# Rescheduling of GpSimd's per-group output assembly in the full (second-block) attention

A Trainium2 kernel in raw Bass, reviewed for correctness before it was run.

## The reference

~~~python
import math
import jax, jax.numpy as jnp
from jax import lax
import numpy as np
D_MODEL = 1024
BATCH = 1
SEQ = 1024
DEPTH = 1
ML_H = 4
ML_HD = D_MODEL // 8
ML_W = ML_H * ML_HD
ML_CONV = 4
ML_CHUNK = 64
ATT_H = 8
ATT_KV = 2
ATT_HD = 64
ATT_W = ATT_H * ATT_HD
WINDOW = 128
ATT_BLOCK = WINDOW
ROPE_THETA = 10000.0
MIX_W = ML_W + ATT_W
IN_COLS = 4 * ML_W + 2 * ML_H + ATT_W + 2 * ATT_KV * ATT_HD
D_FF = 2816
FFN_CONV = 3
N_MOD = 6
RMS_EPS = 1e-6
def rms_norm(x, g):
    xf = x.astype(jnp.float32)
    y = xf * lax.rsqrt(jnp.mean(xf * xf, axis=-1, keepdims=True) + RMS_EPS)
    return (y * g.astype(jnp.float32)).astype(x.dtype)
def causal_dwconv(x, w, b):
    k_len, ch = w.shape
    y = lax.conv_general_dilated(
        x, w[:, None, :].astype(x.dtype), window_strides=(1,),
        padding=((k_len - 1, 0),), dimension_numbers=("NWC", "WIO", "NWC"),
        feature_group_count=ch)
    return y + b.astype(x.dtype)
def rope(x, pos):
    half = x.shape[-1] // 2
    inv = ROPE_THETA ** (-jnp.arange(half, dtype=jnp.float32) / half)
    ang = pos.astype(jnp.float32)[:, None] * inv[None, :]
    cos = jnp.cos(ang)[None, :, None, :]
    sin = jnp.sin(ang)[None, :, None, :]
    xf = x.astype(jnp.float32)
    x1, x2 = xf[..., :half], xf[..., half:]
    return jnp.concatenate([x1 * cos - x2 * sin, x2 * cos + x1 * sin], axis=-1)
def sliding_window_attention(q, k, v, sinks):
    B, S, H, D = q.shape
    G = k.shape[2]
    R = H // G
    nb = S // ATT_BLOCK
    qb = q.reshape(B, nb, ATT_BLOCK, G, R, D)
    kb = k.reshape(B, nb, ATT_BLOCK, G, D)
    vb = v.reshape(B, nb, ATT_BLOCK, G, D)
    pad = ((0, 0), (1, 0), (0, 0), (0, 0), (0, 0))
    kband = jnp.concatenate([jnp.pad(kb, pad)[:, :-1], kb], axis=2)
    vband = jnp.concatenate([jnp.pad(vb, pad)[:, :-1], vb], axis=2)
    s = jnp.einsum('bnqgrd,bnkgd->bngrqk', qb, kband) * (1.0 / math.sqrt(D))
    qi = jnp.arange(ATT_BLOCK)[:, None] + ATT_BLOCK
    kj = jnp.arange(2 * ATT_BLOCK)[None, :]
    rel = qi - kj
    band = (rel >= 0) & (rel < WINDOW)
    kpos = jnp.arange(nb)[:, None, None] * ATT_BLOCK + kj[None] - ATT_BLOCK
    valid = band[None] & (kpos >= 0)
    s = jnp.where(valid[None, :, None, None], s, -jnp.inf)
    sk = sinks.astype(jnp.float32).reshape(G, R)[None, None, :, :, None, None]
    m = jnp.maximum(jnp.max(s, axis=-1, keepdims=True), sk)
    p = jnp.exp(s - m)
    denom = jnp.sum(p, axis=-1, keepdims=True) + jnp.exp(sk - m)
    p = p / denom
    o = jnp.einsum('bngrqk,bnkgd->bnqgrd', p, vband)
    return o.reshape(B, S, H, D)
def mlstm_chunkwise(q, k, v, i_pre, logf):
    B, S, H, D = q.shape
    L = ML_CHUNK
    nc = S // L
    to_c = lambda t: t.reshape(B, nc, L, H, D).transpose(1, 0, 3, 2, 4)
    to_cg = lambda t: t.reshape(B, nc, L, H).transpose(1, 0, 3, 2)
    causal = jnp.tril(jnp.ones((L, L), dtype=bool))
    def step(carry, xs):
        C, n, m = carry
        qc, kc, vc, ic, fc = xs
        b = jnp.cumsum(fc, axis=-1)
        dmat = jnp.where(causal, b[..., :, None] - b[..., None, :] + ic[..., None, :], -jnp.inf)
        m_inter = b + m[..., None]
        m_t = jnp.maximum(m_inter, jnp.max(dmat, axis=-1))
        w_inter = jnp.exp(m_inter - m_t)
        sqk = jnp.einsum('bhtd,bhsd->bhts', qc, kc) * jnp.exp(dmat - m_t[..., None])
        num = jnp.einsum('bhts,bhsd->bhtd', sqk, vc) + \
            w_inter[..., None] * jnp.einsum('bhvk,bhtk->bhtv', C, qc)
        den = jnp.sum(sqk, axis=-1) + w_inter * jnp.einsum('bhk,bhtk->bht', n, qc)
        h = num / jnp.maximum(jnp.abs(den), jnp.exp(-m_t))[..., None]
        b_last = b[..., -1]
        g = b_last[..., None] - b + ic
        m_new = jnp.maximum(b_last + m, jnp.max(g, axis=-1))
        decay = jnp.exp(b_last + m - m_new)
        ws = jnp.exp(g - m_new[..., None])
        C_new = decay[..., None, None] * C + jnp.einsum('bhsv,bhsk->bhvk', vc * ws[..., None], kc)
        n_new = decay[..., None] * n + jnp.einsum('bhs,bhsk->bhk', ws, kc)
        return (C_new, n_new, m_new), h
    init = (jnp.zeros((B, H, D, D), jnp.float32), jnp.zeros((B, H, D), jnp.float32),
            jnp.zeros((B, H), jnp.float32))
    _, hs = lax.scan(step, init, (to_c(q), to_c(k), to_c(v), to_cg(i_pre), to_cg(logf)))
    return hs.transpose(1, 0, 3, 2, 4).reshape(B, S, H, D)
def token_mixer(h, w_in, ml_conv_w, ml_conv_b, ml_i_b, ml_f_b, ml_norm_g,
                attn_sinks, attn_norm_g, w_out):
    B, S, _ = h.shape
    proj = h @ w_in
    cuts = [2 * ML_W, 3 * ML_W, 4 * ML_W, 4 * ML_W + 2 * ML_H, 4 * ML_W + 2 * ML_H + ATT_W]
    qk_ml, v_ml, o_ml, gates, q_at, kv_at = jnp.split(proj, cuts, axis=-1)
    qk_ml = jax.nn.silu(causal_dwconv(qk_ml, ml_conv_w, ml_conv_b)).astype(jnp.float32)
    q_ml = qk_ml[..., :ML_W].reshape(B, S, ML_H, ML_HD)
    k_ml = qk_ml[..., ML_W:].reshape(B, S, ML_H, ML_HD) * (1.0 / math.sqrt(ML_HD))
    v_ml = v_ml.astype(jnp.float32).reshape(B, S, ML_H, ML_HD)
    gates = gates.astype(jnp.float32)
    i_pre = gates[..., :ML_H] + ml_i_b.astype(jnp.float32)
    logf = jax.nn.log_sigmoid(gates[..., ML_H:] + ml_f_b.astype(jnp.float32))
    h_ml = mlstm_chunkwise(q_ml, k_ml, v_ml, i_pre, logf)
    h_ml = rms_norm(h_ml, ml_norm_g)
    h_ml = h_ml * jax.nn.sigmoid(o_ml.astype(jnp.float32).reshape(B, S, ML_H, ML_HD))
    h_ml = h_ml.reshape(B, S, ML_W).astype(h.dtype)
    pos = jnp.arange(S)
    q_at = rope(q_at.reshape(B, S, ATT_H, ATT_HD), pos)
    k_at = rope(kv_at[..., :ATT_KV * ATT_HD].reshape(B, S, ATT_KV, ATT_HD), pos)
    v_at = kv_at[..., ATT_KV * ATT_HD:].astype(jnp.float32).reshape(B, S, ATT_KV, ATT_HD)
    o_at = sliding_window_attention(q_at, k_at, v_at, attn_sinks).reshape(B, S, ATT_W)
    o_at = rms_norm(o_at, attn_norm_g).astype(h.dtype)
    return jnp.concatenate([h_ml, o_at], axis=-1) @ w_out
def conv_ffn(h, w_up, conv_w, conv_b, w_down):
    u = causal_dwconv(h @ w_up, conv_w, conv_b)
    g, val = u[..., :D_FF], u[..., D_FF:]
    return (jax.nn.gelu(g, approximate=True) * val) @ w_down
def first_inputs(seed: int = 0) -> dict:
    key = jax.random.key(seed)
    ks = jax.random.split(key, 24)
    f32 = jnp.float32
    nrm = lambda k, shp, s: jax.random.normal(k, shp, f32) * s
    gain = lambda k, shp: 1.0 + 0.05 * jax.random.normal(k, shp, f32)
    L = DEPTH
    f_bias = jnp.linspace(3.0, 6.0, ML_H, dtype=f32)[None, :] + nrm(ks[7], (L, ML_H), 0.1)
    return {
        "x": nrm(ks[0], (BATCH, SEQ, D_MODEL), 1.0),
        "c": nrm(ks[1], (BATCH, D_MODEL), 1.0),
        "w_ada": nrm(ks[2], (L, D_MODEL, N_MOD * D_MODEL), 0.5 * D_MODEL ** -0.5),
        "b_ada": nrm(ks[3], (L, N_MOD * D_MODEL), 0.02),
        "pre_mix_g": gain(ks[4], (L, D_MODEL)),
        "w_in": nrm(ks[5], (L, D_MODEL, IN_COLS), D_MODEL ** -0.5),
        "ml_conv_w": nrm(ks[6], (L, ML_CONV, 2 * ML_W), ML_CONV ** -0.5),
        "ml_conv_b": nrm(ks[8], (L, 2 * ML_W), 0.02),
        "ml_i_b": nrm(ks[9], (L, ML_H), 0.1),
        "ml_f_b": f_bias,
        "ml_norm_g": gain(ks[10], (L, ML_H, ML_HD)),
        "attn_sinks": nrm(ks[11], (L, ATT_H), 1.0),
        "attn_norm_g": gain(ks[12], (L, ATT_W)),
        "w_out": nrm(ks[13], (L, MIX_W, D_MODEL), MIX_W ** -0.5),
        "post_mix_g": gain(ks[14], (L, D_MODEL)),
        "pre_ffn_g": gain(ks[15], (L, D_MODEL)),
        "w_up": nrm(ks[16], (L, D_MODEL, 2 * D_FF), D_MODEL ** -0.5),
        "ffn_conv_w": nrm(ks[17], (L, FFN_CONV, 2 * D_FF), FFN_CONV ** -0.5),
        "ffn_conv_b": nrm(ks[18], (L, 2 * D_FF), 0.02),
        "w_down": nrm(ks[19], (L, D_FF, D_MODEL), D_FF ** -0.5),
        "post_ffn_g": gain(ks[20], (L, D_MODEL)),
    }
def first_block(x, c, w_ada, b_ada, pre_mix_g, w_in, ml_conv_w, ml_conv_b, ml_i_b,
              ml_f_b, ml_norm_g, attn_sinks, attn_norm_g, w_out, post_mix_g,
              pre_ffn_g, w_up, ffn_conv_w, ffn_conv_b, w_down, post_ffn_g):
    c_act = jax.nn.silu(c)
    for l in range(DEPTH):
        mod = c_act @ w_ada[l] + b_ada[l]
        sh1, sc1, g1, sh2, sc2, g2 = [t[:, None, :] for t in jnp.split(mod, N_MOD, axis=-1)]
        h = rms_norm(x, pre_mix_g[l]) * (1.0 + sc1) + sh1
        y = token_mixer(h, w_in[l], ml_conv_w[l], ml_conv_b[l], ml_i_b[l], ml_f_b[l],
                        ml_norm_g[l], attn_sinks[l], attn_norm_g[l], w_out[l])
        x = x + g1 * rms_norm(y, post_mix_g[l])
        h = rms_norm(x, pre_ffn_g[l]) * (1.0 + sc2) + sh2
        y = conv_ffn(h, w_up[l], ffn_conv_w[l], ffn_conv_b[l], w_down[l])
        x = x + g2 * rms_norm(y, post_ffn_g[l])
    return x
HEAD_DIM = 64
N_Q_HEADS = 8
N_KV_HEADS = 2
Q_PER_KV = N_Q_HEADS // N_KV_HEADS
ATTN_WIDTH = N_Q_HEADS * HEAD_DIM
KV_WIDTH = N_KV_HEADS * HEAD_DIM
ROPE_PAIRS = HEAD_DIM // 4
Q_BLOCK = 128
POOL_WINDOWS = (2, 4, 8, 16)
N_POOL_GROUPS = len(POOL_WINDOWS)
POOL_WIDTH = D_MODEL - ATTN_WIDTH
POOL_GROUP_DIM = POOL_WIDTH // N_POOL_GROUPS
MIX_WIDTH = ATTN_WIDTH + POOL_WIDTH
IN_WIDTH = ATTN_WIDTH + 2 * KV_WIDTH + POOL_WIDTH
D_FF_2 = ((8 * D_MODEL // 3 + 255) // 256) * 256
GRID_W = 64
EPS = 1e-6
def rmsnorm(x, g):
    xf = x.astype(jnp.float32)
    y = xf * lax.rsqrt(jnp.mean(xf * xf, axis=-1, keepdims=True) + EPS)
    return (y * g.astype(jnp.float32)).astype(x.dtype)
def rope_1d(x, ang):
    xf = x.astype(jnp.float32)
    x1, x2 = jnp.split(xf, 2, axis=-1)
    c = jnp.cos(ang)[None, :, None, :]
    s = jnp.sin(ang)[None, :, None, :]
    return jnp.concatenate([x1 * c - x2 * s, x2 * c + x1 * s], axis=-1).astype(x.dtype)
def axial_rope(x, ang_row, ang_col):
    xr, xc = jnp.split(x, 2, axis=-1)
    return jnp.concatenate([rope_1d(xr, ang_row), rope_1d(xc, ang_col)], axis=-1)
def attention_mixer(q, k, v, q_g, k_g, ang_row, ang_col):
    B, S, _ = q.shape
    q = q.reshape(B, S, N_Q_HEADS, HEAD_DIM)
    k = k.reshape(B, S, N_KV_HEADS, HEAD_DIM)
    v = v.reshape(B, S, N_KV_HEADS, HEAD_DIM)
    q = axial_rope(rmsnorm(q, q_g), ang_row, ang_col)
    k = axial_rope(rmsnorm(k, k_g), ang_row, ang_col)
    n_blk = S // Q_BLOCK
    qb = q.reshape(B, n_blk, Q_BLOCK, N_KV_HEADS, Q_PER_KV, HEAD_DIM).transpose(1, 0, 2, 3, 4, 5)
    scale = HEAD_DIM ** -0.5
    def block(qblk):
        s = jnp.einsum('bqkgd,bskd->bkgqs', qblk, k).astype(jnp.float32) * scale
        p = jax.nn.softmax(s, axis=-1)
        return jnp.einsum('bkgqs,bskd->bqkgd', p.astype(v.dtype), v)
    o = lax.map(block, qb)
    return o.transpose(1, 0, 2, 3, 4, 5).reshape(B, S, ATTN_WIDTH)
def pool_mixer(u, pool_w, pool_b, pool_scale):
    B, S, _ = u.shape
    ug = u.reshape(B, S, N_POOL_GROUPS, POOL_GROUP_DIM)
    uf = ug.astype(jnp.float32)
    csum = jnp.concatenate([jnp.zeros_like(uf[:, :1]), jnp.cumsum(uf, axis=1)], axis=1)
    t = jnp.arange(S)
    pooled = []
    for g, w in enumerate(POOL_WINDOWS):
        lo = jnp.clip(t - w // 2, 0, S)
        hi = jnp.clip(t - w // 2 + w, 0, S)
        cnt = (hi - lo).astype(jnp.float32)[None, :, None]
        cg = csum[:, :, g, :]
        mean = (cg[:, hi] - cg[:, lo]) / cnt
        pooled.append(mean - uf[:, :, g, :])
    pooled = jnp.stack(pooled, axis=1).astype(u.dtype)
    y = jnp.einsum('bgsc,gcd->bsgd', pooled, pool_w) + pool_b[None, None]
    return y.reshape(B, S, POOL_WIDTH) * pool_scale
def second_inputs(seed: int = 0) -> dict:
    key = jax.random.key(seed)
    ks = jax.random.split(key, 14)
    f32 = jnp.float32
    def nrm(k, shape, fan_in):
        return jax.random.normal(k, shape, f32) * fan_in ** -0.5
    def gain(k, shape):
        return 1.0 + 0.05 * jax.random.normal(k, shape, f32)
    res_scale = (2 * DEPTH) ** -0.5
    return {
        "x": jax.random.normal(ks[0], (BATCH, SEQ, D_MODEL), f32),
        "norm1_g": gain(ks[1], (DEPTH, D_MODEL)),
        "w_in": nrm(ks[2], (DEPTH, D_MODEL, IN_WIDTH), D_MODEL),
        "q_norm_g": gain(ks[3], (DEPTH, HEAD_DIM)),
        "k_norm_g": gain(ks[4], (DEPTH, HEAD_DIM)),
        "pool_w": nrm(ks[5], (DEPTH, N_POOL_GROUPS, POOL_GROUP_DIM, POOL_GROUP_DIM), POOL_GROUP_DIM),
        "pool_b": 0.02 * jax.random.normal(ks[6], (DEPTH, N_POOL_GROUPS, POOL_GROUP_DIM), f32),
        "pool_scale": gain(ks[7], (DEPTH, POOL_WIDTH)),
        "w_out": nrm(ks[8], (DEPTH, MIX_WIDTH, D_MODEL), MIX_WIDTH) * res_scale,
        "norm2_g": gain(ks[9], (DEPTH, D_MODEL)),
        "w_gate": nrm(ks[10], (DEPTH, D_MODEL, D_FF_2), D_MODEL),
        "w_up": nrm(ks[11], (DEPTH, D_MODEL, D_FF_2), D_MODEL),
        "w_down": nrm(ks[12], (DEPTH, D_FF_2, D_MODEL), D_FF_2) * res_scale,
    }
def second_block(x, norm1_g, w_in, q_norm_g, k_norm_g, pool_w, pool_b, pool_scale,
              w_out, norm2_g, w_gate, w_up, w_down):
    B, S, _ = x.shape
    rows = S // GRID_W
    row = jnp.repeat(jnp.arange(rows), GRID_W).astype(jnp.float32)
    col = (jnp.arange(S) % GRID_W).astype(jnp.float32)
    inv_freq = ROPE_THETA ** (-jnp.arange(ROPE_PAIRS, dtype=jnp.float32) / ROPE_PAIRS)
    ang_row = row[:, None] * inv_freq[None, :]
    ang_col = col[:, None] * inv_freq[None, :]
    splits = [ATTN_WIDTH, ATTN_WIDTH + KV_WIDTH, ATTN_WIDTH + 2 * KV_WIDTH]
    for l in range(DEPTH):
        h = rmsnorm(x, norm1_g[l])
        proj = h @ w_in[l]
        q, k, v, u = jnp.split(proj, splits, axis=-1)
        a = attention_mixer(q, k, v, q_norm_g[l], k_norm_g[l], ang_row, ang_col)
        p = pool_mixer(u, pool_w[l], pool_b[l], pool_scale[l])
        x = x + jnp.concatenate([a, p], axis=-1) @ w_out[l]
        h = rmsnorm(x, norm2_g[l])
        x = x + (jax.nn.silu(h @ w_gate[l]) * (h @ w_up[l])) @ w_down[l]
    return x
def setup_inputs(seed=0):
    out = dict(first_inputs(seed))
    for name, value in second_inputs(seed + 1).items():
        if name != "x":
            out[name + "_2"] = value
    return out
def reference(
    x, c, w_ada, b_ada, pre_mix_g, w_in, ml_conv_w, ml_conv_b, ml_i_b, ml_f_b, ml_norm_g,
    attn_sinks, attn_norm_g, w_out, post_mix_g, pre_ffn_g, w_up, ffn_conv_w, ffn_conv_b, w_down,
    post_ffn_g, norm1_g_2, w_in_2, q_norm_g_2, k_norm_g_2, pool_w_2, pool_b_2, pool_scale_2,
    w_out_2, norm2_g_2, w_gate_2, w_up_2, w_down_2,
):
    x = first_block(
        x, c, w_ada, b_ada, pre_mix_g, w_in, ml_conv_w, ml_conv_b, ml_i_b, ml_f_b, ml_norm_g,
        attn_sinks, attn_norm_g, w_out, post_mix_g, pre_ffn_g, w_up, ffn_conv_w, ffn_conv_b,
        w_down, post_ffn_g,
    )
    return second_block(
        x, norm1_g_2, w_in_2, q_norm_g_2, k_norm_g_2, pool_w_2, pool_b_2, pool_scale_2, w_out_2,
        norm2_g_2, w_gate_2, w_up_2, w_down_2,
    )
_drawn_inputs = setup_inputs
def setup_inputs(seed=0):
    import zlib
    import numpy as np
    out = dict(_drawn_inputs(seed))
    spreads = {}
    factors = {'pre_mix_g': 3.751,
     'ml_conv_b': 8.0,
     'ml_i_b': 200.0,
     'ml_norm_g': 7.46,
     'attn_sinks': 8.0,
     'attn_norm_g': 4.042,
     'post_mix_g': 3.787,
     'pre_ffn_g': 2.773,
     'ffn_conv_b': 6.994,
     'post_ffn_g': 3.962,
     'norm1_g_2': 2.774,
     'q_norm_g_2': 8.0,
     'k_norm_g_2': 8.0,
     'pool_b_2': 6.442,
     'pool_scale_2': 3.127,
     'norm2_g_2': 7.709}
    for name, (base, spread) in spreads.items():
        noise = np.random.default_rng([zlib.crc32(name.encode()), seed]).standard_normal(out[name].shape)
        drawn = base * np.exp(spread * noise) if base else spread * noise
        out[name] = __import__('jax').numpy.asarray(drawn.astype(out[name].dtype))
    for name, factor in factors.items():
        out[name] = (out[name] * factor).astype(out[name].dtype)
    return out
~~~

## The kernel before

This version passed the check below.

Parts that the change does not touch are left out, as marked.

~~~python
import math
from contextlib import ExitStack
import concourse.bass as bass
from concourse import mybir
F32 = mybir.dt.float32
F32R = mybir.dt.float32r
ALU = mybir.AluOpType
ACT = mybir.ActivationFunctionType
AX = mybir.AxisListType
P = 128
D = 1024
T = 1024
DK = D // P
NB = T // P
HALF = 512
FF = 2816
FT = FF // P
ML_H = 4
ML_W = ML_H * P
GATE_COL = 4 * ML_W
EPS = 1e-6
NEG = -1e30
SC = 0.125
RING = 4
RAW = 2
AHEAD = 2
T_IN = 0
N_IN = 22
T_OUT = T_IN + N_IN
T_FF = T_OUT + DK
# ... lines 31 to 34 left out
N_TILES = T_FF2 + 4
PAR_ROWS = [
# ... lines 37 to 42 left out
PAR = {}
# ... lines 44 to 47 left out
class At:
# ... lines 49 to 52 left out
    def val(self, mul=1, add=0):
        return self.off * mul + add if self.i is None else self.i * (self.per * mul) + (self.off * mul + add)
    def half(self, mul=1, add=0):
        return At(self.off // 2, self.i, self.per // 2).val(mul, add)
# ... lines 57 to 79 left out
def block_kernel(nc, a, out):
    ctx = ExitStack()
    with ctx:
        def sb(name, shape, dt=F32):
            return ctx.enter_context(nc.sbuf_tensor(name, shape, dt))
        sems, cleared = {}, []
        def sem(name):
            if name not in sems:
                sems[name] = cleared.pop() if cleared else ctx.enter_context(nc.semaphore(name))
# ... lines 89 to 108 left out
        with nc.sbuf_tensor("selF", [P, ML_H, P], F32) as select_rows, nc.sbuf_tensor("bandR", [P, 2, 2 * P], F32R) as bandR, \
             nc.sbuf_tensor("gateR", [P, 2, DK, 64], F32R) as gateR, nc.sbuf_tensor("gateF", [P, DK, 64], F32) as gateF:
# ... lines 111 to 114 left out
        with nc.sbuf_tensor("row_hi", [P, RING * D], F32) as row_hi:
            pass
        whi = sb("whi", [P, RING, D], F32R)
        with nc.sbuf_tensor("row_lo", [P, RING * D], F32) as row_lo:
            pass
        wlo = sb("wlo", [P, RING, D], F32R)
        with nc.sbuf_tensor("chunk_work", [P, DK * T], F32) as chunk_work:
            pass
        hhi = sb("hhi", [P, DK, T], F32R)
        with nc.sbuf_tensor("lead_work", [P, DK * T], F32) as lead_work:
# ... lines 125 to 127 left out
        FREE_KB = 71
        ATT_KB = 6
        with nc.sbuf_tensor("arena_lead", [P, (FREE_KB - 32 - ATT_KB) * 256], F32), \
             nc.sbuf_tensor("query_operand", [P, ATT_KB * 256], F32R) as att_r, \
             nc.sbuf_tensor("hid_hi", [P, 4, T], F32R) as hidhi, \
             nc.sbuf_tensor("hid_lo", [P, 4, T], F32R) as hidlo:
            pass
        with nc.sbuf_tensor("sum_hi", [P, DK, T], F32R) as sum_hi, nc.sbuf_tensor("sum_lo", [P, DK, T], F32R) as sum_lo:
# ... lines 136 to 145 left out
        ps = [ctx.enter_context(nc.psum_tensor(f"ps{i}", [P, T], F32)) for i in range(4)]
        up, down = ps[0:2], ps[2:4]
        quad = [up[0], up[1], down[0], down[1]]
        x_park = nc.dram_tensor("x_park", (P, DK, T), F32, kind="Internal").ap()
        spill = nc.dram_tensor("spill", (P, 6, T), F32, kind="Internal").ap()
        q_parts = nc.dram_tensor("query_parts", (P, NB, 4, 2, P), F32, kind="Internal").ap()
# ... lines 152 to 304 left out
        ADA_FIRST = 2
# ... lines 306 to 318 left out
        LN_EXP = "natural_log_exp_and_others"
        def coef_col(c, k):
            return coef[:, 8 * c + k:8 * c + k + 1]
        class Norm:
            def __init__(self, name, src, gain, shift, y=None, y_gain=None, x_in=None, x_back=None, given=None, park=True):
# ... lines 324 to 329 left out
                self.op_hi, self.op_lo = sem(name + "_hi"), sem(name + "_lo")
                self.rounds = 2 if y is not None else 1
                self.sums = [given] if y is None else [given, up[0][:, :]]
                self.rstd = [cbuf[:, 2, :], cbuf[:, 3, :]]
            def sp(self, sp):
                if self.park:
                    if self.y is not None:
                        sp.wait_ge(self.x_sum, DK)
                    sp.dma_start(x_park, self.src).then_inc(self.parked, 16)
# ... lines 339 to 342 left out
            def act(self, act):
# ... lines 344 to 353 left out
                for k in range(DK):
                    act.wait_ge(self.scaled, last * DK + k + 1)
                    if self.shift is None:
                        ins = nc.scalar.activation(hhi[:, k, :], cbuf[:, k % 2, :], ACT.Copy)
                    else:
# ... lines 359 to 369 left out
            def dve(self, dve):
                src, y, last = self.src, self.y, self.rounds - 1
                if y is not None:
                    dve.wait_ge(self.rstd_done, 1)
                    for k in range(DK + 1):
# ... lines 375 to 385 left out
                for k in range(DK + 1):
# ... lines 387 to 392 left out
                    if k >= 1:
                        j = k - 1
                        dve.wait_ge(self.op_hi, j + 1)
                        if self.shift is None:
                            ins = nc.vector.tensor_tensor(hlo[:, j, :], cbuf[:, j % 2, :],
                                                          hhi[:, j, :].bitcast(F32), ALU.subtract)
# ... lines 399 to 406 left out
        with nc.Block("setup") as block:
            @block.gpsimd
            def _(pool):
                ch = Chain(pool, s_pool, pool_n)
                for m in (par_in, identF, onesF, pairF, rotA, rotB, causal, selF, band):
                    ch.step(nc.gpsimd.memset(m[tuple([slice(None)] * len(m.shape))], 1.0 if m is onesF else 0.0))
                ch.step(nc.gpsimd.memset(eps, EPS))
                ch.wait()
# ... lines 415 to 558 left out
        class HalfNorm:
            def __init__(self, name, src, gain, shift, full, y=None, y_gain=None, x_in=None, x_back=None,
                         scaled_y=None, keep=None, back_parts=1):
                self.scaled_y, self.keep, self.back_parts = scaled_y, keep, back_parts
                self.shifted = sem(name + "_shifted") if keep is not None and shift is not None else None
                self.src, self.gain, self.shift, self.full = src, gain, shift, full
                self.y, self.y_gain, self.x_in, self.x_back = y, y_gain, x_in, x_back
                self.rounds = 2 if y is not None else 1
                self.squared = [sem(f"{name}_squares{r}") for r in range(self.rounds)]
                self.added = [sem(f"{name}_squares_added{r}") for r in range(self.rounds)]
# ... lines 569 to 575 left out
            def operand(self, k, tok):
                return cbuf[:, k % 2, tok] if self.keep is None else self.keep[:, k, tok]
            def sums(self, r, h):
                return up[r][:, half(h)]
# ... lines 580 to 651 left out
            def dve_operands(self, dve, h, ks):
                tok, n0 = half(h), h * DK
                for k in ks:
                    if k == 0:
                        dve.wait_ge(self.rstd_done[-1], h + 1)
                    if k < DK:
                        if k >= 2 and self.keep is None:
                            dve.wait_ge(self.op_lo, n0 + k - 1)
                        nc.vector.scalar_tensor_tensor(out=self.operand(k, tok), in0=self.src[:, k, tok], scalar=self.gain(k),
                                                       in1=self.rstd(self.rounds - 1, h), op0=ALU.mult,
                                                       op1=ALU.mult).then_inc(self.scaled, 1)
                    if k >= 1:
                        j = k - 1
                        dve.wait_ge(self.op_hi, n0 + j + 1)
                        if self.shift is None or self.shifted:
                            ins = nc.vector.tensor_tensor(hlo[:, j, tok], self.operand(j, tok),
                                                          hhi[:, j, tok].bitcast(F32), ALU.subtract)
# ... lines 669 to 673 left out
            def act_operands(self, act, h, ks):
                tok = half(h)
                for k in ks:
                    act.wait_ge(self.scaled, h * DK + k + 1)
                    if self.shifted:
                        nc.scalar.activation(self.operand(k, tok), self.operand(k, tok), ACT.Identity, bias=self.shift(k))\
                          .then_inc(self.shifted, 1)
                        act.wait_ge(self.shifted, h * DK + k + 1)
                    if self.shift is None or self.shifted:
                        ins = nc.scalar.activation(hhi[:, k, tok], self.operand(k, tok), ACT.Copy)
                    else:
# ... lines 685 to 727 left out
        LATE = len(late_row)
# ... lines 729 to 732 left out
        LATE_FROM = 8
# ... lines 734 to 739 left out
        rows_dram = nc.dram_tensor("gate_rows", (ML_H, T), F32, kind="Internal").ap()
        gains_dram = nc.dram_tensor("gain_rows", (ML_H, T), F32, kind="Internal").ap()
        gains_stored = sem("gain_rows_stored")
        KEY_SCALE = math.log(float(P) ** -0.5)
# ... lines 744 to 756 left out
        ROPED = (0, 2, 3, 4, 5)
# ... lines 758 to 767 left out
        EXP_FROM = 18
# ... lines 769 to 1037 left out
        VA = P + 1
# ... lines 1039 to 1051 left out
        THREE = 3 * VA
# ... lines 1053 to 1069 left out
        c_turned, c_tokens, c_weights, c_values, c_gain = (
            sem("chunk_" + x) for x in ("turned", "tokens", "weights", "values", "gains"))
        c_main, c_update, c_out = (sem("chunk_" + x) for x in ("outputs", "update", "out_turned"))
        c_state, c_zero, c_last, c_den, c_sq, c_log, c_rstd, c_scaled, c_done, c_gained = (
            sem("chunk_" + x) for x in ("state", "ones", "last_head", "den", "squares", "logs", "rstd", "scaled",
# ... lines 1075 to 1164 left out
        def chunk_pe(pe, keys):
# ... lines 1166 to 1176 left out
            def update(c):
# ... lines 1178 to 1185 left out
                mm.then_inc(c_update, 1)
            def outputs(c):
                pe.wait_ge(c_weights, c + 1)
                pe.wait_ge(c_tokens, c + 1)
# ... lines 1190 to 1217 left out
            for c in range(NB):
                outputs(c)
                if c >= 2:
                    turn_back(c - 2)
# ... lines 1222 to 1305 left out
        def attention(name, full, stage, ka, va, mix=None, following=None):
# ... lines 1307 to 1330 left out
            st = sb(name + "_stats", [P, 2, 24])
            units = 4 if full else 1
            per_n = 2 * units
            names = ["keys", "klo", "zeros", "vturned", "vhi", "vlo", "scores", "neg_max", "exp", "recip", "scaled",
                     "turned", "p_hi", "p_lo", "pv", "out"]
            names += ["out_copy"] if full else ["stat", "sum", "band", "sinks", "sink_arg"]
            S = {x: sem(f"{name}_{x}") for x in names}
# ... lines 1338 to 1340 left out
                    nc.scalar.activation(khh[64 * r:64 * r + 64, g, pad:kn], ka[64 * g:64 * g + 64, :],
                                         ACT.Copy, scale=SC if full else 1.0).then_inc(S["keys"], 1)
                def act_keys(self, act, g):
                    self.act_key(act, g, 0)
                    self.act_key(act, g, 1)
                def turned(self):
                    return down[0][:, :].rearrange("p (c g d) -> p c g d", g=2, d=64)
                def act_values(self, act):
                    act.wait_ge(S["vturned"], 1)
                    nc.scalar.activation(vall[:, pad // P:, :, 64:128], self.turned(), ACT.Copy).then_inc(S["vhi"], 1)
                def pool_zeros(self, pool):
                    nc.gpsimd.memset(klo[64:128, :, :].bitcast(F32), 0.0).then_inc(S["zeros"], 1)
                    pool.wait_ge(S["zeros"], 1)
                def pool_key(self, pool, g):
                    pool.wait_ge(S["keys"], 2 * g + 2)
                    nc.gpsimd.tensor_tensor(klo[0:64, g, pad:kn], ka[64 * g:64 * g + 64, :],
                                            khh[64 * g:64 * g + 64, g, pad:kn].bitcast(F32), ALU.subtract).then_inc(S["klo"], 1)
                    pool.wait_ge(S["klo"], g + 1)
                def dve_pads(self, dve):
                    nc.vector.memset(klo[0:64, :, 0:P].bitcast(F32), 0.0)
                    nc.vector.memset(khh[:, :, 0:P].bitcast(F32), 0.0)
                    nc.vector.memset(vall[:, 0, :, :].bitcast(F32), 0.0)
                def dve_keys(self, dve, g):
                    dve.wait_ge(S["keys"], 2 * g + 2)
                    k_, hi = ka[64 * g:64 * g + 64, :], khh[64 * g:64 * g + 64, g, pad:kn].bitcast(F32)
                    if full:
                        ins = nc.vector.scalar_tensor_tensor(out=klo[0:64, g, pad:kn], in0=k_, scalar=SC, in1=hi,
                                                             op0=ALU.mult, op1=ALU.subtract)
                    else:
                        ins = nc.vector.tensor_tensor(klo[0:64, g, pad:kn], k_, hi, ALU.subtract)
                    ins.then_inc(S["klo"], 1)
                def dve_values(self, dve):
                    dve.wait_ge(S["vhi"], 1)
                    nc.vector.tensor_tensor(vall[:, pad // P:, :, 0:64], self.turned(),
                                            vall[:, pad // P:, :, 64:128].bitcast(F32), ALU.subtract).then_inc(S["vlo"], 1)
                def pe(self, pe):
                    for c in range(NB):
                        mm = nc.tensor.transpose(down[0][:, c * P:(c + 1) * P], va[:, c * P:(c + 1) * P], identF[:, :])
                    mm.then_inc(S["vturned"], 1)
            lead = stage(Keys())
            ps_t = down[0]
            ps_o = [down[1][:, 0:512], down[1][:, 512:1024] if full else down[1][:, 0:512]]
            def query_blocks(eng, ahead, body):
                ahead()
                body(At(0), True)
                with eng.Fori(0, 3 if full else 2) as i:
                    body(At(1, i, 2), True)
                    body(At(2, i, 2), True)
                if not full:
                    body(At(5), True)
                    body(At(6), True)
                body(At(7), False)
            def mixing(n, at):
                return not full and n.i is None and n.off == at
            def norm(n, e):
                return (n, e) if e < per_n else (n + 1, e - per_n)
            def unit(n, e):
                return At(n.off * per_n + e, n.i, n.per * per_n)
            def group(n, e):
                return At(n.off * 2 + e // units, n.i, n.per * 2)
            def ge(eng, s, at, add=0):
                if at.off + add > 0:
                    eng.wait_ge(s, at.val(add=add))
            def tokens(n):
                return bass.ds(n.val(P), P)
            def closes(e):
                return e % units == units - 1
            def half_of(pt, e, h):
                if full:
                    return pt.rearrange("p k (r q) -> p k r q", q=P)[:, 4 * h:4 * h + 4, e % 4, :]
                return pt[:, h, :]
            def half_src(h):
                v = ps_t[:, h * HALF:(h + 1) * HALF]
                return v.rearrange("p (k q) -> p k q", q=P) if full else v
            def gr_before(n, e):
                if e > 0:
                    return group(n, e - 1) if closes(e - 1) else None
                return None if n.off == 0 and n.i is None else group(n, 0) + (-1)
            def group_under(n, e):
                if not full:
                    return gr_before(n, e)
                if e < units and n.off == 0 and n.i is None:
                    return None
                return group(n, e) + (-1)
            def gr_closed(n, e):
                if not full:
                    return gr_before(n, e)
                return group_under(n, e) if closes(e) else None
            def side(gr):
                return (gr.off % 2) if full else 0
            parts = 4 if full else 1
            first_block = At(0)
            with nc.Block(name) as block:
                def gpsimd_program(pool):
                    def band(n):
                        ge(pool, S["pv"], At(2 * n.off, n.i, 2 * n.per), -2)
                        nc.gpsimd.tensor_copy(vband[n.off % 2],
                                              lflat[:, bass.ds(n.val(256, o), 512)]).then_inc(S["band"], 1)
                    def outputs(n, gr, g):
                        pool.wait_ge(S["out_copy"], gr.val(add=1))
                        for half in range(2):
                            o_, t_ = (v[0:64, :].rearrange("p (j s t) -> p j s t", s=2, t=P)[:, :, half, :] for v in (osum, otmp))
                            ins = nc.gpsimd.tensor_tensor(qa[64 * half:64 * half + 64, 2 * g:2 * g + 2, tokens(n)],
                                                          o_, t_, ALU.add)
                        ins.then_inc(S["out"], 1)
                        pool.wait_ge(S["out"], gr.val(add=1))
                    def ahead():
                        lead.pool(pool)
                        if not full:
                            pool.wait_ge(S["vlo"], 1)
                            band(At(0))
                            mix.pool_high(pool, 0)
                    def body(n, more):
                        for e in range(per_n):
                            u, sl = unit(n, e), e % 2
                            pool.wait_ge(S["recip"], u.val(add=1))
                            q = 1 if full else 4
                            p = prob[sl].rearrange("p (r k) -> p r k", k=T // q)
                            nc.gpsimd.tensor_tensor(p, p, st[:, sl, 16:16 + q].unsqueeze(2).to_broadcast([P, q, T // q]),
                                                    ALU.mult).then_inc(S["scaled"], 1)
                            if mixing(n, 0):
                                mix.pool_high(pool, 1 + e)
                            if mixing(n, 5) and e == 0:
                                pool.wait_ge(S["out"], NB)
                            if mixing(n, 5) or mixing(n, 6):
                                mix.pool_square(pool, 2 * (n.off - 5) + e)
                            if mixing(n, 6) and e == 0:
                                mix.pool_add(pool, 0)
                            if mixing(n, 7) and e == 0:
                                mix.pool_add(pool, 1)
                            gr = gr_closed(n, e)
                            if gr is not None and full:
                                outputs(n if e >= units else n + (-1), gr, 1 - e // units)
                        if not full and more:
                            band(n + 1)
                        if not full and not more:
                            clear(pool, used_up)
                    query_blocks(pool, ahead, body)
                    if full:
                        outputs(At(NB - 1), group(At(NB - 1), per_n - 1), 1)
                        lead.pool_last(pool)
                        following.pool(pool)
                if full:
                    block.gpsimd(gpsimd_program)
                q_in = [[sem(f"{name}_queries{j}_{b}") for b in range(2)] for j in range(parts)]
                @block.sync
                def _(sp):
                    def fetch(n):
                        q = qsts[n.off % 2].rearrange("p j s t -> p (j s t)").bitcast(F32)
                        w = 1024 // parts
                        src = q_parts[:, bass.ds(n.val(), 1), :, :, :].rearrange("p n j s t -> p (n j s t)")
                        ge(sp, S["scores"], unit(n, 0), -per_n)
                        if n.off == 1:
                            sp.wait_ge(S["scores"], 1)
                        for j in range(parts):
                            if full and n.off == 0 and n.i is None:
                                lead.sp_query(sp, j)
                            sp.dma_start(q[:, j * w:(j + 1) * w], src[:, j * w:(j + 1) * w]).then_inc(q_in[j][n.off % 2], 16)
                    def body(n, more):
                        if more:
                            fetch(n + 1)
                    if full:
                        lead.sp(sp)
                        query_blocks(sp, lambda: fetch(first_block), body)
                        following.sp(sp)
                    else:
                        lead.sp(sp, lambda: fetch(first_block))
                        query_blocks(sp, lambda: None, body)
                @block.scalar
                def _(act):
                    def exponentials(n, e):
                        n, e = norm(n, e)
                        u, sl = unit(n, e), e % 2
                        act.wait_ge(S["neg_max"], u.val(add=1))
                        ge(act, S["turned"], At(2 * u.off, u.i, 2 * u.per), -2)
                        if full:
                            nc.scalar.activation(prob[sl], up[sl][:, :], ACT.Exp, bias=st[:, sl, 4:5],
                                                 accum_out=st[:, sl, 8:9]).then_inc(S["exp"], 1)
                        else:
                            for r in range(4):
                                nc.scalar.activation(prob[sl][:, r * wk:(r + 1) * wk], up[sl][:, r * wk:(r + 1) * wk],
                                                     ACT.Exp, scale=SC, bias=st[:, sl, 4 + r:5 + r],
                                                     accum_out=st[:, sl, 8 + r:9 + r])
                            act.wait_ge(S["sink_arg"], u.val(add=1))
                            nc.scalar.activation(st[:, sl, 12:16], st[:, sl, 12:16], ACT.Exp).then_inc(S["exp"], 1)
                    def ahead():
                        lead.act(act)
                        exponentials(At(0), 0)
                    def body(n, more):
                        for e in range(per_n):
                            if full and n.off == 0 and n.i is None:
                                lead.act_unit(act, e)
                            if e + 1 < per_n or more:
                                exponentials(n, e + 1)
                            u, gr = unit(n, e), group(n, e)
                            if mixing(n, 7) and e == 1:
                                mix.act_first_root(act)
                            if e % units == 0:
                                ge(act, S["pv"], gr, -1)
                            for h in range(2):
                                act.wait_ge(S["turned"], u.val(2, h + 1))
                                nc.scalar.activation(half_of(pths[(e // units) % 2], e, h), half_src(h),
                                                     ACT.Copy).then_inc(S["p_hi"], 1)
                            gr = gr_closed(n, e)
                            if gr is not None and full:
                                copy_out(gr)
                            elif gr is not None:
                                take_out(n if e else n + (-1), gr, ((e - 1) // units) % 2)
                        if not more and full:
                            mix.act_early(act)
                            copy_out(group(n, per_n - 1))
                        elif not more:
                            take_out(n, group(n, per_n - 1), 1)
                    def take_out(n, gr, g):
                        act.wait_ge(S["pv"], gr.val(add=1))
                        for half in range(2):
                            o_ = ps_o[side(gr)][0:64, :].rearrange("p (j s t) -> p j s t", s=2, t=P)[:, :, half, :]
                            ins = nc.scalar.activation(qa[64 * half:64 * half + 64, 2 * g:2 * g + 2, tokens(n)], o_,
                                                       ACT.Copy)
                        ins.then_inc(S["out"], 1)
                    def copy_out(gr):
                        act.wait_ge(S["pv"], gr.val(add=1))
                        ge(act, S["out"], gr)
                        nc.scalar.activation(otmp[0:64, :], ps_o[side(gr)][64:128, :], ACT.Copy)
                        nc.scalar.activation(osum[0:64, :], ps_o[side(gr)][0:64, :], ACT.Copy).then_inc(S["out_copy"], 1)
                    query_blocks(act, ahead, body)
                    if full:
                        following.act(act)
                if not full:
                    block.gpsimd(gpsimd_program)
                @block.tensor
                def _(pe):
                    def scores(n, e, first=False):
                        n, e = norm(n, e)
                        u = unit(n, e)
                        if full and e % 2 == 0 or e == 0:
                            pe.wait_ge(q_in[e // 2][n.off % 2], n.half(16, 16))
                        ge(pe, S["exp"], u, -1)
                        acc, q = up[e % 2], qsts[n.off % 2]
                        if full:
                            g, h = e // 4, e
                            for hf in range(2):
                                ks = slice(hf * HALF, (hf + 1) * HALF)
                                nc.tensor.matmul(acc[:, ks], q[:, h // 2, h % 2, :], khh[:, g, ks], start=True, stop=False)
                                mm = nc.tensor.matmul(acc[:, ks], q[:, h // 2, h % 2, :], klo[:, g, ks], start=False,
                                                      stop=True)
                        else:
                            mask = 0 if n.off == 0 and n.i is None else 1
                            keys = bass.ds(n.val(P), 2 * P)
                            for pr in range(2):
                                nc.tensor.matmul(acc[:, pr * HALF:(pr + 1) * HALF], identR[:, :],
                                                 bandR[:, mask:mask + 1, :].to_broadcast([P, 2, 2 * P]),
                                                 start=True, stop=False, skip_group_check=True)
                                for r in (2 * pr, 2 * pr + 1):
                                    h = 4 * e + r
                                    o_ = acc[:, r * wk:(r + 1) * wk]
                                    nc.tensor.matmul(o_, q[:, h // 2, h % 2, :], khh[:, e, keys], start=False,
                                                     stop=False, skip_group_check=True)
                                    mm = nc.tensor.matmul(o_, q[:, h // 2, h % 2, :], klo[:, e, keys], start=False,
                                                          stop=(r % 2 == 1), skip_group_check=True)
                        mm.then_inc(S["scores"], 1)
                    def turn(n, e):
                        u, sl = unit(n, e), e % 2
                        pe.wait_ge(S["scaled"], u.val(add=1))
                        for h in range(2):
# ... lines 1606 to 1611 left out
                            mm.then_inc(S["turned"], 1)
                    def values(gr, g, last, keys=range(nkc)):
                        if keys[0] == 0:
                            pe.wait_ge(S["p_lo"], last.val(2, 2))
                            ge(pe, S["out"], gr, -1 if full else 0)
                        if not full:
                            pe.wait_ge(S["band"], gr.half(1, 1))
                        o_ = ps_o[side(gr)]
                        for k in keys:
                            if full:
# ... lines 1622 to 1626 left out
                            else:
                                v = vband[(gr.off // 2) % 2][:, (2 * k + g) * P:(2 * k + g + 1) * P]
                                v_lo, v_hi = v[:, 0:64], v[:, 64:128]
                                nc.tensor.matmul(o_[0:64, :], v_hi, pths[g][:, k, :], start=(k == 0), stop=False)
# ... lines 1631 to 1647 left out
                    def body(n, more):
                        for e in range(per_n):
                            if full and n.off == 0 and n.i is None:
                                if e == 2:
                                    pe.wait_ge(S["klo"], 2)
                                if e == units:
                                    pe.wait_ge(pooling.biased, 3)
                            if e + 2 < per_n or more:
# ... lines 1656 to 1661 left out
                            turn(n, e)
                            if full and n.off == 0 and n.i is None:
                                lead.pe_unit(pe, e)
                            if group_under(n, e) is not None:
                                if full:
                                    part = e % units
                                    values(group_under(n, e), 1 - e // units, unit(n, e) + (-1),
                                           range(2 * part, 2 * part + 2))
                                else:
                                    values(gr_before(n, e), ((e - 1) // units) % 2, unit(n, e) + (-1))
                        if not more and not full:
                            mix.pe_tile(pe, 1)
# ... lines 1674 to 1679 left out
                def _(dve):
# ... lines 1681 to 1707 left out
                    def split_probs(n, e):
                        u = unit(n, e)
                        i = (e // units) % 2
                        for h in range(2):
                            dve.wait_ge(S["p_hi"], u.val(2, h + 1))
# ... lines 1713 to 1729 left out
                    def body(n, more):
                        for e in range(per_n):
                            if full and n.off == 0 and n.i is None:
                                lead.dve_unit(dve, e)
                            if e + 1 < per_n or more:
# ... lines 1735 to 1781 left out
        class Mix:
# ... lines 1783 to 1796 left out
            def pool_high(self, pool, j):
                nc.gpsimd.tensor_copy(hhi[:, j, :], self.tile(j)).then_inc(self.op_hi, 1)
# ... lines 1799 to 1847 left out
            def act(self, act):
# ... lines 1849 to 1851 left out
                nc.scalar.activation(hhi[:, 3, :], self.tile(3), ACT.Copy).then_inc(self.op_hi, 1)
# ... lines 1853 to 1861 left out
            def low(self, dve, j):
                dve.wait_ge(self.op_hi, j + 1)
                nc.vector.tensor_tensor(hlo[:, j, :], self.tile(j), hhi[:, j, :].bitcast(F32), ALU.subtract)\
# ... lines 1865 to 1993 left out
        class SplitFeedForward:
            PAIRS = FT
            Q = FT // 2
            SUM_AT = {1: 2, 2: 3, 4: 1, 6: 4}
            T_AT = {1: (0, 0), 3: (0, 1), 2: (4, 1), 4: (4, 0)}
            T_OF = {1: 2, 2: 3, 4: 1, 5: 4}
            T_SPLITS = [(i, k) for k in range(4) for i in (1, 3, 2)] + [(4, k) for k in range(4)]
            DOWN = (("11", None, None, 0), ("12", None, None, 1), ("22", None, None, 6), ("sum", None, None, 4),
                    ("21", "11", ALU.subtract, 5), ("21", "22", ALU.add, 3), ("12", "sum", ALU.subtract, 2))
            UNITS = 7 * Q
            SUMS_FROM = 4 * Q
            X_PARTS = ((0, 1), (4, 1), (4, 0), (0, 0))
            X_UNITS = (12, 14, 16, 18) + tuple(range(3 * Q + 1, 3 * Q + 9)) + (45, 47, 49, 51)
            BEHIND = (3, 7, 7, 7, 7, 4)
            IN_LAST = {3: (0, 1), 4: (2, 3), 5: (4,), 6: (5, 6)}
            COL1 = 1
            FIRST = tuple(range(7))
            def __init__(self, name, base, y, lead, norm, gate_w, val_w, v0, down_w, finish):
# ... lines 2012 to 2017 left out
                self.hid_blocks = nc.dram_tensor(name + "_blocks", (7, self.Q, P, HALF), F32, kind="Internal").ap()
                self.down_sums = nc.dram_tensor(name + "_sums", (self.Q, P, HALF), F32, kind="Internal").ap()
# ... lines 2020 to 2099 left out
            def store_hidden(self, sp, q):
                F = self.F
# ... lines 2102 to 2109 left out
            def store_hidden_sums(self, sp, q):
                F = self.F
# ... lines 2112 to 2140 left out
            def sp(self, sp):
                F = self.F
# ... lines 2143 to 2261 left out
            def pe(self, pe):
                F = self.F
# ... lines 2264 to 2302 left out
            def act_second_gate(self, act, j):
                F = self.F
# ... lines 2305 to 2420 left out
            def dve_ended(self, dve, i):
                F = self.F
# ... lines 2423 to 2516 left out
            def pool_operands(self, pool, k):
                F = self.F
# ... lines 2519 to 2542 left out
            def pool(self, pool):
                F = self.F
# ... lines 2545 to 2567 left out
        band_park = nc.dram_tensor("band_park", (P, 2, 2 * P), F32, kind="Internal").ap()
        class ConvFeedForward(SplitFeedForward):
            COL1 = 0
            FIRST = (0, 3, 6, 1, 2, 4, 5)
            TAIL = ("x_in", "tap0", "step0", "conv0", "tap", "step", "conv", "gelu", "prod", "band")
# ... lines 2573 to 2613 left out
            def sp(self, sp):
                F = self.F
# ... lines 2616 to 2947 left out
            def dve_ended(self, dve, i):
                F = self.F
# ... lines 2950 to 3011 left out
        PADT = T + 16
# ... lines 3013 to 3018 left out
        class Pooling:
# ... lines 3020 to 3035 left out
            def sums(self, pool, g, n):
# ... lines 3037 to 3041 left out
                for lv in range(g + 1):
                    d = 1 << lv
                    span -= d
                    self.link(pool, nc.gpsimd.tensor_tensor(nxt[:, 0:span], cur[:, 0:span], cur[:, d:d + span], ALU.add))
                    cur, nxt = nxt, (two if nxt is one else one)
                return cur[:, 8 - (1 << g):8 - (1 << g) + T], nxt[:, 0:T - 16]
            def ends(self, pool, g, s):
# ... lines 3049 to 3286 left out
        class Operands:
# ... lines 3288 to 3292 left out
            def hi(self, act, j):
# ... lines 3294 to 3297 left out
                nc.scalar.activation(hhi[:, j, :], self.tile(j), ACT.Copy).then_inc(self.op_hi, 1)
            def low(self, dve, j):
                dve.wait_ge(self.op_hi, self.order.index(j) + 1)
                nc.vector.tensor_tensor(hlo[:, j, :], self.tile(j), hhi[:, j, :].bitcast(F32), ALU.subtract)\
# ... lines 3302 to 3435 left out
        class Output:
            EARLY, LATE = range(NB // 2, NB), range(NB // 2)
# ... lines 3438 to 3505 left out
_INS = ["x", "c", "w_ada", "b_ada", "pre_mix_g", "w_in", "ml_conv_w", "ml_conv_b", "ml_i_b", "ml_f_b", "ml_norm_g",
# ... lines 3507 to 3509 left out
def position_tables():
# ... lines 3511 to 3515 left out
    one = _np.tile(ang1, (4, 1))
# ... lines 3517 to 3519 left out
    two = _np.tile(_np.concatenate([row, row, col, col]), (2, 1))
# ... lines 3521 to 3526 left out
def kernel(**inputs):
# ... lines 3528 to 3534 left out
    for name, v in given.items():
        arrays[f"in_{name}"] = v
        args[name] = nc.dram_tensor(f"in_{name}", v.shape, mybir.dt.from_np(v.dtype), kind="ExternalInput").ap()
    out = nc.dram_tensor("out", (1, T, D), F32, kind="ExternalOutput").ap()
# ... lines 3539 to 3542 left out
~~~

## The change

In the full attention, GpSimd scales the probabilities of each unit and also adds the two halves of a finished group's output into `qa`. The add waits for ScalarE's `out_copy`, so placing it directly after the unit that closes the group can hold up the scaling of later units. The change moves the add to a fixed slot, the third unit of each group of four. It names the group through the unit two places earlier, so that the copies have time to land. The windowed attention is meant to stay as it was.

~~~diff
--- before.py
+++ after.py
@@ -1467,11 +1467,13 @@
                             if mixing(n, 6) and e == 0:
                                 mix.pool_add(pool, 0)
                             if mixing(n, 7) and e == 0:
                                 mix.pool_add(pool, 1)
-                            gr = gr_closed(n, e)
-                            if gr is not None and full:
-                                outputs(n if e >= units else n + (-1), gr, 1 - e // units)
+                            if full and e % units == 2:
+                                b = e - 2
+                                gr = gr_closed(n, b)
+                                if gr is not None:
+                                    outputs(n if b >= units else n + (-1), gr, 1 - b // units)
                         if not full and more:
                             band(n + 1)
                         if not full and not more:
                             clear(pool, used_up)
~~~

## The check

The check is the build for the chip, then a run in the instruction-level simulator with its race detector on. The run must end, and the outputs must be finite and agree with the reference within bounds. The ways it can end:

A. it passes
B. a data race: two accesses to the same memory (SBUF, PSUM or DRAM) that nothing orders, a PSUM bank conflict among them
C. a semaphore race: a wait that different increments can meet, or an increment or clear that is not ordered with a wait and can change what the wait sees
D. deadlock or hang: instructions wait on each other for ever, whether the build finds the cycle, the simulator stops, or the run times out
E. NaN or inf turns up in an output or on the way
F. wrong values: finite, but they differ from the reference by more than the check allows
G. a read of memory that was never written or still holds another tile's data, or an access out of bounds
H. the build refuses the kernel: no space, an operand or instruction that the hardware rules do not allow, or a check of the builder such as low-precision accumulation
I. the chip stops the program with an error

## The review, before the run

**Least trusted place: which units now reach `outputs`.** In the full attention `units = 4` and `per_n = 8`.

The new code runs under `if full and e % units == 2`, so e is 2 or 6. With `b = e - 2`, b is 0 or 4. It then asks `gr = gr_closed(n, b)`.

For full, that function is `return group_under(n, e) if closes(e) else None`, and `closes(e)` is `e % units == units - 1`. For b = 0 and b = 4 the remainder is 0, not 3. `gr` is therefore None for every n and both slots, and `outputs` is never called from `body`.

Before the change it was called at e = 7 of n = 0 and at e = 3 and e = 7 of n = 1..7. That is 15 calls for groups 0..14, and the tail call after `query_blocks` handled group 15.

**Semaphore `out`.**
- In the full path the visible increment is `ins.then_inc(S["out"], 1)` inside `outputs`. `take_out` also increments it, but ScalarE calls that only when not full.
- The supply is now one increment, from the tail `outputs(At(NB - 1), group(At(NB - 1), per_n - 1), 1)`. That call first waits for `out_copy` >= 16.
- ScalarE's side still uses `gr_closed(n, e)` at the closing units. `copy_out(0)` at n = 0, e = 7 needs no `out`, because `ge` skips a zero wait, so `out_copy` becomes 1.
- The next call is in the first loop trip, n = `At(1, i, 2)`, e = 3. There `group(n, 3) + (-1)` is `At(1, i, 4)`, and `ge(act, S["out"], gr)` waits for `out` >= 1 at i = 0. Nothing supplies it.

**Following the stall.**
- ScalarE has issued the exponentials through unit 12 and stops in `copy_out(1)`.
- GpSimd needs `recip` for unit 13, which needs an exponential that ScalarE will never issue. It does not reach its tail, and the tail would wait for 16 copies against 1.
- TensorE reaches `values` for group 2 at n = 1, e = 4, where `ge(pe, S["out"], gr, -1 if full else 0)` also wants `out` >= 1.
- The cycle closes: ScalarE waits for GpSimd's `out`, and GpSimd waits for ScalarE's exponentials and copies.

**Would the slot work if the group were selected?** Suppose `group_under(n, b)` had been used. At e = 2 GpSimd would wait for the copy of group 2n-1. TensorE issues that group's last two key blocks only at e = 3, since `part = e % units` and the range is `2 * part` to `2 * part + 1`.

ScalarE's copy also sits behind `turned` of unit 3, and `turn` waits for `scaled` of unit 3. GpSimd would issue that scaling only after the blocked `outputs`. This also hangs, so the slot is too early by itself. Closing unit 3 plus a delay of two would be e = 5.

**Buffers before the stall.** `otmp` and `osum` are written once by `copy_out(0)` and not overwritten, because the next write is behind the failed wait. `qa` gets no write from `outputs`, so there is no new conflict with query fetches. The PSUM halves `ps_o[side(gr)]` hold groups 0 and 1, and the third group is blocked by its wait. No data race precedes the hang.

**Checked and safe.**
- Windowed attention: the old `gr` was used on GpSimd only when `full`, so nothing changes there. `band`, `mix` and `clear` are untouched.
- Shapes, dtypes and operands of `outputs` are unchanged, so there is no new instruction for the build to refuse.
- `b // units` and `b >= units` would give g and n consistent with `group_under`, but that code is not reached.
- Numerics: the output is never produced, so wrong values and NaN come after the hang, if at all.

A pass would need another increment of `out` in the omitted lines. The self-wait `pool.wait_ge(S["out"], gr.val(add=1))` fits exactly one increment per group, so that is very unlikely.

Chances: A 2%, B 1%, C 1%, D 93%, E 0%, F 1%, G 1%, H 1%, I 0%.

Forecast: D

## The result

The version deadlocked.

~~~text
DeadlockException: Deadlock detected!
simulate(): machine quiescent with 17 timeline(s) still parked — deadlock:
  core 0 I-14957: parked on DeviceAcquire { device: Engine { engine: PE, component: WAIT_STAGE }, role: OTHER, parts: DeviceParts { mask: 65535, mode: 0 } }
  core 0 I-14957: parked on SemWait { wait: SyncWait { sync_type: semaphore, id: 230, ant_name: Some("attn_neg_max"), wait_mode: sem_ge_reg, wait_value: None, wait_reg: Some("PE_tmp_14954") }, receive_overhead_ns: 29 }
  core 0 I-14958: parked on DeviceAcquire { device: Engine { engine: PE, component: WAIT_STAGE }, role: OTHER, parts: DeviceParts { mask: 65535, mode: 0 } }
  core 0 I-14959: parked on DeviceAcquire { device: Engine { engine: PE, component: WAIT_STAGE }, role: OTHER, parts: DeviceParts { mask: 65535, mode: 0 } }
  core 0 I-14960: parked on DeviceAcquire { device: Engine { engine: PE, component: WAIT_STAGE }, role: OTHER, parts: DeviceParts { mask: 65535, mode: 0 } }
  core 0 I-14962: parked on DeviceAcquire { device: Engine { engine: PE, component: WAIT_STAGE }, role: OTHER, parts: DeviceParts { mask: 65535, mode: 0 } }
  core 0 I-21259: parked on SemWait { wait: SyncWait { sync_type: semaphore, id: 237, ant_name: Some("attn_pv"), wait_mode: sem_ge_reg, wait_value: None, wait_reg: Some("DVE_tmp_21246") }, receive_overhead_ns: 7 }
  core 0 I-21261: parked on DeviceAcquire { device: Engine { engine: DVE, component: WAIT_STAGE }, role: OTHER, parts: DeviceParts { mask: 65535, mode: 0 } }
  core 0 I-22824: parked on SemWait { wait: SyncWait { sync_type: semaphore, id: 239, ant_name: Some("attn_stat"), wait_mode: sem_ge_reg, wait_value: None, wait_reg: Some("SP_tmp_6311") }, receive_overhead_ns: 0 }
  core 0 I-5130: parked on SemWait { wait: SyncWait { sync_type: semaphore, id: 236, ant_name: Some("attn_p_lo"), wait_mode: sem_ge_reg, wait_value: None, wait_reg: Some("Pool_tmp_5127") }, receive_overhead_ns: 35 }
  core 0 I-5132: parked on DeviceAcquire { device: Engine { engine: Pool, component: WAIT_STAGE }, role: OTHER, parts: DeviceParts { mask: 65535, mode: 0 } }
  core 0 I-8923: parked on SemWait { wait: SyncWait { sync_type: semaphore, id: 230, ant_name: Some("attn_neg_max"), wait_mode: sem_ge_reg, wait_value: None, wait_reg: Some("Activation_tmp_8869") }, receive_overhead_ns: 8 }
  core 0 I-8924: parked on DeviceAcquire { device: Engine { engine: Activation, component: WAIT_STAGE }, role: OTHER, parts: DeviceParts { mask: 65535, mode: 0 } }
[cut]
~~~

## The repair

A later version passed the same check. Against the failing version:

~~~diff
--- before.py
+++ after.py
@@ -1462,30 +1462,30 @@
                                 mix.pool_high(pool, 1 + e)
                             if mixing(n, 5) and e == 0:
                                 pool.wait_ge(S["out"], NB)
                             if mixing(n, 5) or mixing(n, 6):
                                 mix.pool_square(pool, 2 * (n.off - 5) + e)
                             if mixing(n, 6) and e == 0:
                                 mix.pool_add(pool, 0)
                             if mixing(n, 7) and e == 0:
                                 mix.pool_add(pool, 1)
-                            if full and e % units == 2:
-                                b = e - 2
-                                gr = gr_closed(n, b)
-                                if gr is not None:
-                                    outputs(n if b >= units else n + (-1), gr, 1 - b // units)
+                            if full and e % units == 1 and not (n.off == 0 and n.i is None):
+                                pool.wait_ge(S["scaled"], u.val(add=1))
+                                outputs(n + (-1), group(n, 0) + (-2 if e < units else -1), e // units)
                         if not full and more:
                             band(n + 1)
                         if not full and not more:
                             clear(pool, used_up)
                     query_blocks(pool, ahead, body)
                     if full:
-                        outputs(At(NB - 1), group(At(NB - 1), per_n - 1), 1)
+                        pool.wait_ge(S["scaled"], NB * per_n)
+                        for e in (0, units):
+                            outputs(At(NB - 1), group(At(NB - 1), e), e // units)
                         lead.pool_last(pool)
                         following.pool(pool)
                 if full:
                     block.gpsimd(gpsimd_program)
                 q_in = [[sem(f"{name}_queries{j}_{b}") for b in range(2)] for j in range(parts)]
                 @block.sync
                 def _(sp):
                     def fetch(n):
                         q = qsts[n.off % 2].rearrange("p j s t -> p (j s t)").bitcast(F32)
~~~

## Which parts matter

Each of these was run through the same check:

- only the part of the repair at lines 1471 to 1475 (from `if full and e % units == 2:`) of the failing version: deadlocked, as before
- only the part of the repair at lines 1482 to 1482 (from `outputs(At(NB - 1), group(At(NB - 1), per_n - 1), 1)`) of the failing version: deadlocked, as before

## Why

The fault is in the selection of the group. In the full attention `units = 4` and `per_n = 8`, so `if full and e % units == 2:` holds at e = 2 and e = 6, and `b = e - 2` is 0 or 4. The next line calls `gr_closed(n, b)`, which returns `group_under(n, e) if closes(e) else None`. `closes` demands a remainder of 3, but b always has remainder 0, so `gr` is always None. The 15 calls of `outputs` that the loop body made before, for groups 0 to 14, are gone. Only the tail call for group 15 is left.

In the full path the only visible increment of `S["out"]` is in `outputs`. ScalarE still runs its own schedule:

- `copy_out(0)` at n = 0, e = 7. `ge` skips a wait of 0, so `out_copy` becomes 1.
- At n = 1 (first loop trip), e = 3, `exponentials` for unit 12 is issued first. Then `copy_out(1)` reaches `ge(act, S["out"], gr)`, which wants `out` >= 1.

Code order of waiter and holder: on ScalarE, `copy_out(1)` precedes the exponentials of unit 13, which come at e = 4. On GpSimd, the only increment of `out` is in the tail, after the scaling of every unit. GpSimd stops at `pool.wait_ge(S["recip"], u.val(add=1))` for unit 13. That reciprocal needs the exponentials ScalarE has not issued. So ScalarE waits for GpSimd's `out`, and GpSimd waits, through VectorE, for ScalarE.

TensorE stops in `values` for group 2, at n = 1, e = 4, where `ge(pe, S["out"], gr, -1 if full else 0)` also wants 1. The sync engine's fetch of n = 3 wants 16 scores, and unit 15's are missing.

The semaphore names in the message are misleading. `sem` reuses physical semaphores through `cleared.pop()`, and "attn_stat" belongs to a name that only the windowed attention creates. The printed ids fit that attention's `names` in order: neg_max 230, p_lo 236, pv 237, stat 239. If the full attention popped them in reverse, then 239 is its `scores`, 237 its `exp`, 236 its `recip` and 230 its `out`. That matches the counted stall on all five engines: TensorE and ScalarE share 230, GpSimd is on 236, VectorE on 237 and the sync engine on 239. The lines that clear the semaphores are left out, so this mapping is inferred.

The repair cures the fault, because it restores one increment per group.

- **In the body**, `outputs` runs at e = 1 and e = 5 for n = 1 to 7, with groups 2n-2 and 2n-1. That is groups 0 to 13. Group 0 is released at n = 1, e = 1, before `copy_out(1)` asks for it at e = 3. At e = 5 group 1 has been copied without needing any later scaling. The exclusion of the first n keeps out groups that do not exist.
- **In the tail**, groups 14 and 15 are both put out.

The runs of parts show that neither piece suffices. With the tail alone the body still supplies nothing. With the body alone the count stops at 14: ScalarE's `copy_out(15)` wants `out` >= 15, while the old tail first waits for `out_copy` >= 16. Where those two runs stopped is not printed; the counts above are from the code.

The two added waits on `S["scaled"]` wait for GpSimd's own earlier increments, so they cannot supply `out`. They were never run apart from the lines around them, so whether another part of the check needs them is not settled.

## On a chip

Yes, by the code it would hang on a chip too, because the wait on `out` has no increment that can come before it. The Trainium skill's "Debugging Trainium Hangs" lists an unsatisfiable set of semaphore waits as a cause of kernel hangs, but no chip run is shown.

## The review in hindsight

The forecast was right, and the deciding step was evaluating the predicate at the new argument: "For b = 0 and b = 4 the remainder is 0, not 3." The review then found the first wait that would starve, `copy_out(1)` at n = 1, e = 3, and the stall point at unit 13. The parked engines agree with that once the reused semaphore ids are mapped.

Its side argument, that e = 2 is too early even with the right group, was not run. Its suggestion that the closing unit plus two "would be e = 5" matches the repair's slot for odd groups.

The remark is right for that slot, but as a repair it would be incomplete. A delay of two units pushes group 14, which closes at n = 7, e = 7, past the end of the loop. The unchanged tail puts out only group 15, and the run with only the body repaired deadlocked. Applying its own count of 16 groups to the suggested slot would have shown this.

## What to carry to other kernels

When a call is moved to another step of a software pipeline, evaluate every predicate that selects its work at the new index, and count the calls over all trips against the waits that consume them. A delayed slot can also move the last items past the end of the loop, so the tail has to be recounted: here the body fix alone still deadlocked. When semaphores are recycled, do not take the names in a deadlock message at face value; match ids and engines to the waits in the code.
